# A block of semaphore-ordered DMA experiments ahead of the column roll, with smaller staging pools for the wrapped columns

A Trainium2 kernel in Tile, reviewed for correctness before it was run.

## The reference

~~~python
import numpy as np
def setup_inputs():
    return {
        "x": np.random.randn(8192, 8192).astype(np.float32),
        "shift": 100,
    }
def reference(x: np.ndarray, shift: int) -> np.ndarray:
    return np.roll(x, shift, axis=1)
import numpy as _np_drawn
_drawn = setup_inputs
def setup_inputs():
    _np_drawn.random.seed(242627970)
    return _drawn()
~~~

## The kernel before

This version passed the check below.

~~~python
from contextlib import ExitStack
import concourse.bass as bass
import concourse.tile as tile
from concourse import bass_utils, mybir
from concourse._compat import with_exitstack
@with_exitstack
def kernel_body(
    ctx: ExitStack,
    tc: tile.TileContext,
    x: bass.AP,
    shift: int,
    out: bass.AP,
):
    nc = tc.nc
    n_rows, n_cols = x.shape
    s = shift % n_cols
    a = -(-s // 128) * 128
    if 0 < a <= 384 and a + 128 <= n_cols:
        a += 128
    g = a - s
    P = nc.NUM_PARTITIONS
    engines = [nc.sync, nc.scalar]
    n_chunks = 16
    rows = n_rows // n_chunks
    xm = x.rearrange("(c e j) w -> c j e w", e=16, j=4)
    om = out.rearrange("(c e j) w -> c j e w", e=16, j=4)
    if a < n_cols:
        blocks = n_rows // 64
        mid = (a + n_cols) // 256 * 128
        for c in range(blocks):
            parts = ((a, mid), (mid, n_cols)) if c >= blocks - 4 and a < mid else ((a, n_cols),)
            for j in range(4):
                for lo, hi in parts:
                    engines[j % 2].dma_start(out=om[c, j, :, lo:hi], in_=xm[c, j, :, lo - s:hi - s])
    if a == 0:
        return
    if a > 512:
        for i in range(n_chunks):
            r = slice(i * rows, (i + 1) * rows)
            nc.gpsimd.dma_start(out=out[r, :s], in_=x[r, n_cols - s:])
            if g > 0:
                nc.gpsimd.dma_start(out=out[r, s:a], in_=x[r, :g])
        return
    Q, J = 4, 4
    n_st = n_rows // (P * Q * J)
    reads = ctx.enter_context(tc.tile_pool(name="reads", bufs=n_st))
    heads = ctx.enter_context(tc.tile_pool(name="heads", bufs=n_st))
    xt = x.rearrange("(k p j q) c -> k q p j c", q=Q, j=J, p=P)
    ot = out.rearrange("(k p j q) c -> k q p j c", q=Q, j=J, p=P)
    tiles = []
    for k in range(n_st):
        t = reads.tile([P, Q - 1, J, a], x.dtype)
        h = heads.tile([P, Q, J, a], x.dtype)
        for q in range(1, Q):
            lead = bass.AP(tensor=x.tensor, offset=(k * P * J * Q + q) * n_cols - s,
                           ap=[[J * Q * n_cols, P], [Q * n_cols, J], [1, a]])
            nc.gpsimd.dma_start(out=t[:, q - 1], in_=lead)
        nc.gpsimd.dma_start(out=h[:, Q - 1, :, :s], in_=xt[k, Q - 1, :, :, n_cols - s:])
        nc.vector.tensor_copy(h[:, :Q - 1, :, :s], t[:, :, :, :s])
        if g > 0:
            nc.gpsimd.dma_start(out=h[:, 0, :, s:], in_=xt[k, 0, :, :, :g])
            nc.vector.tensor_copy(h[:, 1:, :, s:], t[:, :, :, s:])
        tiles.append(h)
    for k, h in enumerate(tiles):
        for q in range(Q):
            nc.gpsimd.dma_start(out=ot[k, q, :, :, :a], in_=h[:, q])
_INS = ['x', 'shift']
_OUTS = [((8192, 8192), 'float32')]
_NUMBERS = {'shift': 100}
def kernel(**inputs):
    import numpy as _np
    import concourse.bacc as _bacc
    import concourse.tile as _tile
    from concourse import mybir as _mybir
    from concourse.bass_utils import run_bass_kernel_spmd as _run
    nc = _bacc.Bacc("TRN2", target_bir_lowering=False, num_devices=1)
    arrays, args = {}, []
    for name in _INS:
        if name in _NUMBERS:
            args.append(_NUMBERS[name])
            continue
        a = _np.ascontiguousarray(inputs[name])
        if a.dtype.kind in "iu":
            a = a.astype(_np.int64)
        arrays[f"in_{name}_dram"] = a
        args.append(nc.dram_tensor(f"in_{name}_dram", a.shape, _mybir.dt.from_np(a.dtype), kind="ExternalInput").ap())
    for i, (shape, dtype) in enumerate(_OUTS):
        dt = _mybir.dt.from_np(_np.dtype(dtype))
        args.append(nc.dram_tensor(f"out_{i}_dram", shape, dt, kind="ExternalOutput").ap())
    with _tile.TileContext(nc) as tc:
        kernel_body(tc, *args)
    r = _run(nc, [arrays], core_ids=[0])
    got = tuple(r.results[0][f"out_{i}_dram"] for i in range(len(_OUTS)))
    return got[0]
~~~

## The change

The version measures how DRAM-to-DRAM copies behave with different outer dimensions, row strides, run lengths and idle gaps, and beside SBUF loads and stores. The experiments run first, in one critical section with two hand-kept semaphores, and an all-engine barrier follows. The complete roll then runs, so every column of `out` is rewritten with its final value. The staging tiles for the first 256 columns shrink to `J = 1` and one buffer per pool, to make room for the 155 KiB probe tile.

~~~diff
--- before.py
+++ after.py
@@ -2,8 +2,71 @@
 import concourse.bass as bass
 import concourse.tile as tile
 from concourse import bass_utils, mybir
 from concourse._compat import with_exitstack
+def probe(ctx, tc, x, out, s, a):
+    nc = tc.nc
+    pool = ctx.enter_context(tc.tile_pool(name="probe", bufs=1))
+    t = pool.tile([128, 39680], x.dtype)
+    N = x.shape[1]
+    total = x.shape[0] * N
+    sems = [tc.alloc_semaphore("probe_sp"), tc.alloc_semaphore("probe_act")]
+    counts = [0, 0]
+    queues = [nc.sync, nc.scalar]
+    def group(jobs):
+        for job in jobs:
+            q, dst, src, cap = (tuple(job) + (None,))[:4]
+            kw = {"max_dma_last_dim": cap} if cap else {}
+            queues[q].dma_start(out=dst, in_=src, **kw).then_inc(sems[q], 16)
+            counts[q] += 16
+        for eng in queues:
+            for q in range(2):
+                if counts[q]:
+                    eng.wait_ge(sems[q], counts[q])
+    def flat(t_, offset, dims):
+        assert offset >= 0 and offset + sum(st * (n - 1) for st, n in dims) < total, (offset, dims)
+        return bass.AP(tensor=t_.tensor, offset=offset, ap=[list(d) for d in dims])
+    def copy(k, P, m, S, L=7936, dst0=a, src0=a - s, q=0, cap=None):
+        dims = [[P, k], [S, m], [1, L]]
+        return (q, flat(out, dst0, dims), flat(x, src0, dims), cap)
+    with tc.tile_critical():
+        M = 64
+        def flatk(k, L, total_bytes=24 << 20):
+            w = L // 4
+            m = total_bytes // (k * L)
+            dims = [[w, k], [k * w, m], [1, w]]
+            return [(0, flat(out, 256, dims), flat(x, 256 - s, dims))]
+        def rest(n):
+            for _ in range(n):
+                group([(0, t[:1, :64], flat(x, 0, [[N, 1], [1, 64]]))])
+        group([copy(12, 4 * N, M, 64 * N)])
+        rest(8)
+        group([copy(12, 4 * N, M, 64 * N)])
+        group([copy(12, 2 * N, M, 32 * N)])
+        group([copy(12, N, M, 16 * N)])
+        group([copy(12, 8 * N, M - 8, 128 * N)])
+        group([copy(12, 4 * N, M, 64 * N, dst0=a + 2 * N)])
+        group([copy(12, 4 * N, M, 64 * N, dst0=a + 32 * N)])
+        group([copy(12, 4 * N, M, 64 * N, dst0=a + 1024)])
+        group(flatk(12, 8448))
+        group(flatk(12, 33024))
+        for k in (11, 10, 9, 8):
+            group([copy(k, 4 * N, M, 64 * N)])
+        L6 = [(0, t[:, 7936 * i:7936 * (i + 1)], flat(x, (4096 + 128 * i) * N, [[N, 128], [1, 7936]])) for i in range(5)]
+        S6 = [(0, flat(out, (4096 + 128 * i) * N, [[N, 128], [1, 7936]]), t[:, 7936 * i:7936 * (i + 1)]) for i in range(5)]
+        C6 = [copy(16, 4 * N, 40, 64 * N, q=1)]
+        group(L6)
+        group(L6 + C6)
+        group(S6 + C6)
+        group(S6)
+        group([(0, t[:, :64], flat(x, 0, [[N, 128], [1, 64]]))]) if True else group(L6 + [(1,) + j[1:] for j in S6[:1]])
+        for r in (0, 2, 8, 20):
+            rest(r)
+            group([copy(13, 4 * N, 32, 64 * N)])
+        for r in (0, 2, 8, 20):
+            rest(r)
+            group([copy(16, 4 * N, 32, 64 * N)])
+    tc.strict_bb_all_engine_barrier()
 @with_exitstack
 def kernel_body(
     ctx: ExitStack,
     tc: tile.TileContext,
@@ -19,8 +82,9 @@
         a += 128
     g = a - s
     P = nc.NUM_PARTITIONS
     engines = [nc.sync, nc.scalar]
+    probe(ctx, tc, x, out, s, a)
     n_chunks = 16
     rows = n_rows // n_chunks
     xm = x.rearrange("(c e j) w -> c j e w", e=16, j=4)
     om = out.rearrange("(c e j) w -> c j e w", e=16, j=4)
@@ -40,12 +104,12 @@
             nc.gpsimd.dma_start(out=out[r, :s], in_=x[r, n_cols - s:])
             if g > 0:
                 nc.gpsimd.dma_start(out=out[r, s:a], in_=x[r, :g])
         return
-    Q, J = 4, 4
+    Q, J = 4, 1
     n_st = n_rows // (P * Q * J)
-    reads = ctx.enter_context(tc.tile_pool(name="reads", bufs=n_st))
-    heads = ctx.enter_context(tc.tile_pool(name="heads", bufs=n_st))
+    reads = ctx.enter_context(tc.tile_pool(name="reads", bufs=1))
+    heads = ctx.enter_context(tc.tile_pool(name="heads", bufs=1))
     xt = x.rearrange("(k p j q) c -> k q p j c", q=Q, j=J, p=P)
     ot = out.rearrange("(k p j q) c -> k q p j c", q=Q, j=J, p=P)
     tiles = []
     for k in range(n_st):
~~~

## The check

The check is the build for the chip, then a run in the instruction-level simulator with its race detector on. The run must end, and the outputs must be finite and agree with the reference within bounds. The ways it can end:

A. it passes
B. a data race: two accesses to the same memory (SBUF, PSUM or DRAM) that nothing orders, a PSUM bank conflict among them
C. a semaphore race: a wait that different increments can meet, or an increment or clear that is not ordered with a wait and can change what the wait sees
D. deadlock or hang: instructions wait on each other for ever, whether the build finds the cycle, the simulator stops, or the run times out
E. NaN or inf turns up in an output or on the way
F. wrong values: finite, but they differ from the reference by more than the check allows
G. a read of memory that was never written or still holds another tile's data, or an access out of bounds
H. the build refuses the kernel: no space, an operand or instruction that the hardware rules do not allow, or a check of the builder such as low-precision accumulation
I. the chip stops the program with an error

## The review, before the run

With `shift=100`, the code has s=100, a=256 and g=156.

**Semaphores in `group`.** Each DMA adds 16 and `counts[q]` follows it. Both `nc.sync` and `nc.scalar` then wait on both semaphores for the running total. The Trainium skill's DMA page warns about a partial wait while several DMAs share a semaphore. Here `L6` puts five DMAs on one semaphore, but the wait asks for all 80 increments.

Scalar may lag on `wait_ge(sems[0], c)` while sync issues the next group. Sync issues only after it has seen c itself, so later increments cannot stand in for missing ones. Sync's queue issues 110 DMAs (1760) and scalar's two (32). `counts[1]` is zero until the first `C6`, and its wait is skipped until then.

**Probe tile `t`.** `L6` fills columns 0..39679 on all 128 partitions before `S6` reads any of them. The second `L6`, the `rest` writes and the final 64-column load each follow a full wait. No byte is read unwritten.

**`out` inside the probe.** Each destination pattern names an element once:
- 12 steps of 4N reach 44N, under the outer stride of 64N. The 2N, N and 8N forms reach 22N, 11N and 88N, under 32N, 16N and 128N.
- `flatk(12, 8448)` has w=2112 and m=248; `flatk(12, 33024)` has w=8256 and m=63. Both tile without overlap.
- `dst0=a+1024` spills into columns 0..1023 of the next row, but its rows are at least four apart.
- `C6` stays in rows 0..2556 while `S6` starts at row 4096, so `S6 + C6` is disjoint.

The largest row touched is 7128, and `flat` asserts the bound.

**Probe against the real roll.** Several probe copies put wrong values in `out`. Both issuing engines wait for every probe DMA, and `tc.strict_bb_all_engine_barrier()` follows, so the gpsimd stores are ordered too. The main loop rewrites columns 256..8191 in 128 blocks of 64 rows. The heads rewrite columns 0..255 in 16×512 rows. No probe value survives.

**Space.** The probe tile takes 158720 B per partition, `reads` 3×256×4=3072 and `heads` 4096. The total is 165888 B, about 162 KiB, under the roughly 208 KiB usable.

**`bufs=1` with sixteen tiles kept in `tiles`.** This place deserves the least trust. Every `h` is written in the first loop, but its stores stand in the second: `nc.gpsimd.dma_start(out=ot[k, q, :, :, :a], in_=h[:, q])`. In strict program order, h1's first write would wait for h0's slot, whose release depends on stores further down the same gpsimd queue.

Tile assigns the slot at first write and may move other ready work ahead. The stores of h0 need only h0's two DMAs and two vector copies, the copies fed by t0. They need nothing from h1 or t1. The dependency chain is h0 writes, h0 stores, release, h1 writes. t1 can load once t0's copies finish, and t2 waits for the copies into h1. There is no cycle, so the scheduler can drain one `k` at a time.

**Indices with `J=1`.** Row is 512k+4p+q. The lead read starts at row r minus 100 elements, for q≥1 only, so its offset is never negative. Its first 100 elements become the head of row r-1 and the other 156 belong to row r. `h[:, 3, :, :s]` and `h[:, 0, :, s:]` fill the two remaining pieces, so `h` is completely written before its stores.

**Other checks.** The main DMAs and the head stores touch disjoint columns. All transfers are fp32 copies, with no cast and no arithmetic. `max_dma_last_dim` is never passed because every `cap` is None. The longest run is 33024 bytes, and descriptor counts are far below the HWDGE limit on the DMA page. The extra traffic is finite, with no loop on a runtime condition.

Chances: A 83%, B 3%, C 3%, D 6%, E 0.5%, F 1%, G 1%, H 2%, I 0.5%.

Forecast: A

## The result

The version passed the check. It also gave the right result on a Trainium2 chip.

## Which parts matter

Each of these was run through the same check:

- the change without its part at lines 23 to 23 (from `n_chunks = 16`) of the kernel before: passed the check
- the change without its part at lines 44 to 47 (from `Q, J = 4, 4`) of the kernel before: was refused by the build ("ValueError: Not enough space for pool "heads" with 64 kb per partition, max_allocated=0 in MemoryType.SB. There was 4.84375 kb per partition left /   Pool allocated at kernel.py:111 /   line 155, in kernel: kernel_body(tc, *args)")

## Why

**Space.** `probe` enters its pool on the `ExitStack` of `kernel_body`, so `t = pool.tile([128, 39680], x.dtype)` keeps 155 KiB per partition while the later pools are allocated. The run with the old lines from `Q, J = 4, 4` decides this point. There `n_st` is 4, `reads` needs 4 × 12 = 48 KiB and `heads` needs 4 × 16 = 64 KiB.

The build refused `heads` with 4.84375 kb left. That fits a usable 207.84375 KiB less 155 and 48. With the new lines the pools need 3 + 4 KiB, which makes 162 KiB in all.

That run put back `J` and both `bufs` together. By count, `bufs` is what saves the space. With `J = 1` and `bufs=n_st`, `n_st` is 16 and the pools need 48 and 64 KiB again. With `J = 4` and `bufs=1` they need 12 + 16 KiB, which fits. Neither variant was run.

**One slot per pool.** In code order, the first write to the second `h` stands in the first loop. The stores that read the first `h` stand after it, in `for k, h in enumerate(tiles):`. The earlier-placed write therefore waits for later-placed stores, and both are issued through gpsimd. In strict code order that would never resolve.

The stores of the first `h` need only the two gpsimd loads and two vector copies that fill it. None of these needs a later tile. Tile may move ready work ahead, so the stores can go first, release the slot and let the next `k` start. Keeping `h` in the Python list `tiles` holds no slot.

Leaving out the `probe(ctx, tc, x, out, s, a)` call also passed. The single-slot arrangement therefore does not depend on the barrier or on the probe's timing. A real dependence of one trip's stores on a later trip's `h` would close a cycle; this was not run.

**Semaphores.** Each DMA adds 16 and `counts[q] += 16` follows it. At the end of every group, both engines run `eng.wait_ge(sems[q], counts[q])` on the full total. Neither issues the next group before all earlier increments have arrived, so a later DMA cannot supply a missing one.

This also orders the scalar-queue `C6` against sync's copies of the same rows, and `S6` against the loads of `t`. Had each engine waited only on its own semaphore, the two queues would be unordered where they write the same part of `out`; this was not run.

**Destinations.** Each pattern's inner rows fit under its outer stride: 12 rows at a step of 4N reach 44N under 64N, and 16 such rows reach 60N. The `dst0=a + 1024` copy spills 1024 columns into the next row, but its rows are four apart. In `group(S6 + C6)` the two writers use rows 4096 and up and rows up to 2556.

**Wrong probe values.** `flatk`, `S6` and the offset copies leave values in `out` that differ from the roll. The main loop rewrites columns 256 to 8191 in 128 blocks of 64 rows. The head stores rewrite columns 0 to 255 in 16 blocks of 512 rows.

The gpsimd engine never waits on the probe's semaphores. `tc.strict_bb_all_engine_barrier()` stands between the probe and its stores. No run removed that line while keeping the probe, so the evidence does not show whether Tile's own tracking would have ordered them without it.

**Not settled.** A check of the outputs says nothing of the timings that the probe sets out to measure.

## On a chip

The version also gave the right result on a Trainium2 chip, so no wrong probe value survived the roll on the run shown. The order among the probe's own DMAs leaves no trace in the output, because the roll rewrites every column. The Trainium skill's page "DMA: Bandwidth & Descriptors" says that up to 16 engines finish one DMA independently and that when one DMA's destination rows overlap in HBM, the bytes that remain can change from run to run. One correct run alone would therefore not prove the order; the full-count waits in the code do that for the probe's own DMAs.

## The review in hindsight

The forecast was right. The step that decided it was following `bufs=1` past the code order: the review noted that the stores of the first `h` "need nothing from h1 or t1" and found no cycle. The pass without the probe call bears that out for the pools alone.

The space sum was also right, and the refused build agrees with its method, and with its figure of roughly 208 KiB, to within a fraction of a KiB.

There is one slip in the counts. The review says "Sync's queue issues 110 DMAs (1760)". Counting the groups gives 22 up to and including the `k` loop, 20 for the four groups that use `L6` and `S6`, 1 for the 64-column load, and 2 × 34 in the last two loops. That makes 111, or 1776. The forecast does not rest on it, because the waits use `counts[q]` itself.

## What to carry to other kernels

When a large scratch tile is added, add up all pools that are open at once as bytes per tile times `bufs`; shrinking a tile while `bufs` follows the trip count may save nothing. When `bufs` falls below the number of tiles kept in a list, check whether each tile's last readers need anything from a later tile. If they do, the slots can deadlock; if they do not, Tile may be able to move them ahead of the write that waits for the slot, and the build shows whether it could. For hand-kept DMA semaphores, it is enough for ordering behind the earlier DMAs that every engine that uses the bytes again first waits for the full total of every queue that used them, or stands behind such waits, for example through a barrier as gpsimd does here.
